# A change to a kernel

A Trainium2 kernel in Tile. Each change is traced through the code before it is run; then its result is given, and at the end why.

## The inputs

From the reference program:

~~~python
D_MODEL = 1024
BATCH = 1
SEQ = 256
DEPTH = 2
CHUNK = 64
N_MEM = 256
ROPE_THETA = 10000.0
LN_EPS = 1e-5
POOL_GROUPS = 4
POOL_GROUP_DIM = 128
POOL_WINDOWS = (2, 4, 8, 16)
POOL_WIDTH = POOL_GROUPS * POOL_GROUP_DIM
ATT_HEADS = 8
ATT_HEAD_DIM = 64
ATT_WIDTH = ATT_HEADS * ATT_HEAD_DIM
IDX_HEADS = 8
IDX_HEAD_DIM = 64
TOPK_MAX = 256
Q_BLOCK = 128
MEM_HEADS = 4
MEM_HEAD_DIM = 128
MEM_WIDTH = MEM_HEADS * MEM_HEAD_DIM
N_BRANCH = 3
BRANCH_WIDTH = 512
IN_WIDTHS = (POOL_WIDTH, ATT_WIDTH, ATT_WIDTH, ATT_WIDTH, IDX_HEADS * IDX_HEAD_DIM,
             IDX_HEAD_DIM, IDX_HEADS, MEM_WIDTH, N_BRANCH * D_MODEL)
D_IN = sum(IN_WIDTHS)
N_EXPERTS = 16
N_GROUPS = 4
EXPERTS_PER_GROUP = N_EXPERTS // N_GROUPS
TOP_K_EXPERTS = 2
GROUP_SCORE_TOPK = 2
D_EXPERT = 512
MOE_BLOCK = 128
DN_ALPHA = (2 * DEPTH) ** 0.25
DN_BETA = (8 * DEPTH) ** -0.25
kernel_name = 'hybrid_pool_dsa_mem_moe_deepnorm'
_drawn_inputs = setup_inputs
def setup_inputs(seed: int = 0) -> dict:
    key = jax.random.key(seed)
    ks = jax.random.split(key, 20)
    f32 = jnp.float32
    nrm = lambda k, shape, scale: jax.random.normal(k, shape, f32) * scale
    return {
        'x': nrm(ks[0], (BATCH, SEQ, D_MODEL), 1.0),
        'mem': nrm(ks[1], (BATCH, N_MEM, D_MODEL), 1.0),
        'positions': jnp.broadcast_to(jnp.arange(SEQ, dtype=jnp.int32)[None], (BATCH, SEQ)),
        'w_in': nrm(ks[2], (DEPTH, D_MODEL, D_IN), D_MODEL ** -0.5),
        'b_in': nrm(ks[3], (DEPTH, D_IN), 0.02),
        'pool_w': nrm(ks[4], (DEPTH, POOL_GROUPS, POOL_GROUP_DIM, POOL_GROUP_DIM), POOL_GROUP_DIM ** -0.5),
        'pool_scale': 1.0 + nrm(ks[5], (DEPTH, POOL_WIDTH), 0.02),
        'w_mem_kv': nrm(ks[6], (DEPTH, D_MODEL, 2 * MEM_WIDTH), D_MODEL ** -0.5),
        'w_br': nrm(ks[7], (DEPTH, N_BRANCH, BRANCH_WIDTH, D_MODEL), DN_BETA * BRANCH_WIDTH ** -0.5),
        'w_out': nrm(ks[8], (DEPTH, D_MODEL, D_MODEL), DN_BETA * D_MODEL ** -0.5),
        'ln1_g': 1.0 + nrm(ks[9], (DEPTH, D_MODEL), 0.02),
        'ln1_b': nrm(ks[10], (DEPTH, D_MODEL), 0.02),
        'w_router': nrm(ks[11], (D_MODEL, N_EXPERTS), D_MODEL ** -0.5),
        'router_bias': nrm(ks[12], (N_EXPERTS,), 0.01),
        'w1': nrm(ks[13], (DEPTH, N_EXPERTS, D_MODEL, D_EXPERT), D_MODEL ** -0.5),
        'w3': nrm(ks[14], (DEPTH, N_EXPERTS, D_MODEL, D_EXPERT), D_MODEL ** -0.5),
        'w2': nrm(ks[15], (DEPTH, N_EXPERTS, D_EXPERT, D_MODEL), DN_BETA * D_EXPERT ** -0.5),
        'ln2_g': 1.0 + nrm(ks[16], (DEPTH, D_MODEL), 0.02),
        'ln2_b': nrm(ks[17], (DEPTH, D_MODEL), 0.02),
    }
def setup_inputs(seed=0):
    import zlib
    import numpy as np
    out = dict(_drawn_inputs(seed))
    spreads = {}
    factors = {'b_in': 3.962, 'pool_scale': 6.046}
    for name, (base, spread) in spreads.items():
        noise = np.random.default_rng([zlib.crc32(name.encode()), seed]).standard_normal(out[name].shape)
        drawn = base * np.exp(spread * noise) if base else spread * noise
        out[name] = __import__('jax').numpy.asarray(drawn.astype(out[name].dtype))
    for name, factor in factors.items():
        out[name] = (out[name] * factor).astype(out[name].dtype)
    return out
~~~

## The kernel

This version passes the check below. Parts that the changes do not touch are left out, as marked.

~~~python
import math
from contextlib import ExitStack
import numpy as np
import concourse.bacc as _bacc
import concourse.bass as bass
import concourse.tile as tile
from concourse import mybir
from concourse.bass_utils import run_bass_kernel_spmd
F32 = mybir.dt.float32
F32R = mybir.dt.float32r
BF = mybir.dt.bfloat16
I32 = mybir.dt.int32
U32 = mybir.dt.uint32
AF = mybir.ActivationFunctionType
OP = mybir.AluOpType
AX = mybir.AxisListType
PSUM = bass.MemoryType.PSUM
D = 1024
T = 256
NL = 2
NE = 16
CAP = 64
ALPHA = float((2 * NL) ** 0.25)
EPS = 1e-5
WINDOWS = (2, 4, 8, 16)
LOOK = 2
BUDGET = (1.8, 1.3)
CREDIT = 2
DELAY = {}
HOOK = None
POOL_EVERY = 3
C_ID, C_RK, C_FIX, C_I4, C_SGN, C_INVF, C_TRI, C_N = 0, 128, 192, 256, 260, 261, 262, 390
P_BC, P_PS, P_LN, P_RB, P_WR, P_N = 0, 90, 98, 162, 178, 306
B_IQ, B_Q, B_K, B_MQ, B_U, B_G, B_IKW, NB = 0, 4, 8, 12, 16, 20, 44, 45
def body(tc, out, xT, xtok, memT, pos, cst, par, pw, vb, lnr, wi, wik, wm, wb, wo, w1, w3, w2):
    nc = tc.nc
    ctx = ExitStack()
    V, S, G = nc.vector, nc.scalar, nc.gpsimd
    ctx.enter_context(tc.manual_schedule())
    cp = ctx.enter_context(tc.tile_pool(name="cp", bufs=1))
    slots = ctx.enter_context(tc.tile_pool(name="slots", bufs=1))
    spl = ctx.enter_context(tc.tile_pool(name="spl", bufs=3))
    sm = ctx.enter_context(tc.tile_pool(name="sm", bufs=2))
    ps = ctx.enter_context(tc.tile_pool(name="ps", bufs=2, space=PSUM))
    def pj(name):
        return ps.tile([128, 512], F32, name=name, tag="pj", bufs=2)
    def at(name):
        return ps.tile([128, 512], F32, name=name, tag="at", bufs=4)
    def tr(name):
        return ps.tile([128, 512], F32, name=name, tag="tr", bufs=2)
    NH = 18
    fl_ = [f"H{i}" for i in range(NH)]
    held = {}
    stream = []
    live = {}
    nxt = [0]
    limit = [0]
    def take(name, shape, dt=F32):
        assert fl_, (name, sorted(held))
        h = fl_.pop(0)
        held[name] = h
        return slots.tile(shape, dt, name=name, tag=h)
    def pump():
        while nxt[0] < len(stream) and fl_ and len(live) < limit[0]:
            key, shape, src = stream[nxt[0]]
            t = take("ck_" + "_".join(map(str, key)), shape)
            nc.sync.dma_start(t, src)
            live[key] = t
            nxt[0] += 1
    def free(*names):
        for n in names:
            fl_.append(held.pop(n))
        pump()
    def ring(n):
        limit[0] = n
        pump()
    def get(*key):
        return live[key]
    def done(*key):
        live.pop(key)
        free("ck_" + "_".join(map(str, key)))
    def plan(l):
        def add(key, src, c):
            stream.append(((l,) + key, [128, src.shape[-1] // c, c], src.rearrange("p (k c) -> p k c", c=c)))
        pos_ = {"iq": 0, "q": 1, "k": 2, "v": 3, "mq": 4, "u": 5}
        order = ("iq", "ikw", "mk", "mv", "q", "k", "v", "u", "mq") if l == 0 else (
            "mk", "mv", "iq", "ikw", "q", "k", "v", "u", "mq")
        for nm in order:
# ... lines 89 to 109 left out
    C = cp.tile([128, C_N], F32, name="C")
    P = cp.tile([128, P_N], F32, name="P")
    xt = cp.tile([128, 2, D], F32, name="xt")
    ident = C[:, C_ID:C_ID + 128]
    wr = P[:, P_WR:P_WR + 128].rearrange("p (k e) -> p k e", e=16)
    tri = cp.tile([128, 128], BF, name="tri")
    ones = cp.tile([128, 128], BF, name="ones")
    onef = cp.tile([1, 128], F32, name="onef")
    half = cp.tile([128, 2], F32, name="half")
    gs8 = cp.tile([128, 2, 8], F32, name="gs8")
    cosT = cp.tile([128, T], F32, name="cosT")
    sinT = cp.tile([128, T], F32, name="sinT")
    def bc1(a, n):
        return a.rearrange("p (o k) -> p o k", o=1).broadcast_to([128, n, a.shape[-1]])
    def bcl(a, n):
        return a.rearrange("p (k o) -> p k o", o=1).broadcast_to([128, a.shape[-1], n])
    def bias(l, b):
        return P[:, P_BC + l * NB + b:P_BC + l * NB + b + 1]
    def ln_col(l, w, k):
        o = P_LN + (l * 4 + w) * 8 + k
        return P[:, o:o + 1]
# ... lines 131 to 133 left out
    chains = []
    flags = {}
    def tick():
        now[0] += 1
        for i in range(2):
            credit[i] = min(credit[i] + BUDGET[i], CREDIT * BUDGET[i])
        run_chains()
    def run_chains(all_=False):
        moved = True
        while moved and (min(credit) > 0 or all_):
            moved = False
            for ch in list(chains):
                if ch[1] is not None and not ch[1]():
                    continue
                ch[1] = None
                lab = (ch[2], ch[3])
                if lab in DELAY and lab not in waited and not all_:
                    waited.add(lab)
                    ch[1] = after(DELAY[lab])
                    moved = True
                    break
                label[0] = lab
                ch[3] += 1
                try:
                    r = next(ch[0])
                except StopIteration:
                    label[0] = None
                    chains.remove(ch)
                    moved = True
                    break
                label[0] = None
                if callable(r):
                    ch[1] = r
                else:
                    credit[0] -= r[0]
                    credit[1] -= r[1]
                moved = True
                break
    label = [None]
    waited = set()
    PE = HOOK(nc.tensor, label) if HOOK else nc.tensor
    def chain(g, name):
        chains.append([g, None, name, 0])
    def flag(*names):
        return lambda: all(n in flags for n in names)
    def after(n):
        t = now[0] + n
        return lambda: now[0] >= t
    deferred = []
    def run_deferred():
        while deferred:
            deferred.pop(0)()
    def unit(view, a, b, fn):
        queue.append((split(view, a, b), fn))
        run_deferred()
        if len(queue) > LOOK:
            step()
    def step():
        (h, lo), fn = queue.pop(0)
        fn(h, lo)
        tick()
    def flush():
        while queue:
            run_deferred()
            step()
        run_deferred()
    def settle():
        stuck = 0
        while chains and stuck < 64:
            n = now[0]
            k = [(len(chains), tuple(c[3] for c in chains))]
            run_chains(True)
            stuck = stuck + 1 if k[0] == (len(chains), tuple(c[3] for c in chains)) else 0
            now[0] += 1
        if chains:
            finish()
    def finish():
        flush()
        while chains:
            n = len(chains)
            run_chains(True)
            now[0] += 1
    def split_x(raw, nm):
        hi = take(nm + "_h", [128, 8, 256], F32R)
        lo = take(nm + "_l", [128, 8, 256], F32R)
        for q in range(4):
            qs = slice(2 * q, 2 * q + 2)
            S.copy(hi[:, qs], raw[:, qs])
            V.tensor_tensor(lo[:, qs], raw[:, qs], hi[:, qs].bitcast(F32), op=OP.subtract)
        return hi, lo
    nsplit = [0]
    def split(view, a, b):
        t = spl.tile([128, 2, 1024], F32R, name="wsp", tag="sp")
        hi = t[:, 0, 0:a * b].rearrange("p (a b) -> p a b", b=b)
        lo = t[:, 1, 0:a * b].rearrange("p (a b) -> p a b", b=b)
        S.copy(hi, view)
        nsplit[0] += 1
        (G if nsplit[0] % POOL_EVERY == 0 else V).tensor_tensor(lo, view, hi.bitcast(F32), op=OP.subtract)
        return hi, lo
    def mm3(p, ah, al, bh, bl, first, last):
        PE.matmul(p, ah, bh, start=first, stop=False)
        PE.matmul(p, ah, bl, start=False, stop=False)
        PE.matmul(p, al, bh, start=False, stop=last)
    def unit_cm(l, nm, i, c, x, evac, m=128, last=False):
        ck = get(l, nm, i)
        def fn(h, lo):
            p = pj(nm)[0:m, 0:256]
            for k in range(8):
                mm3(p, h[:, k], lo[:, k], x[0][:, k], x[1][:, k], k == 0, k == 7)
            evac(p)
        unit(ck[:, :, c * m:(c + 1) * m], 8, m, fn)
        if last:
            done(l, nm, i)
    def units_cm4(l, nm, x, evac):
        for i in range(2):
            for c in range(2):
                def ev(p, b=2 * i + c):
                    evac(b, p)
                    if b == 3:
                        flags[nm] = 1
                unit_cm(l, nm, i, c, x, ev, last=c == 1)
    def units_tm(l, nm, x, evac):
        for hf in range(2):
            ck = get(l, nm, hf)
            box = []
            for u in range(2):
                def fn(h, lo, u=u, hf=hf, box=box):
                    if u == 0:
                        box.extend((at if hf else pj)(nm) for _ in range(2))
                    for i in range(2):
                        for kk in range(4):
                            k = 4 * u + kk
                            xs = slice(i * 128, (i + 1) * 128)
                            mm3(box[i][:, 0:256], x[0][:, k, xs], x[1][:, k, xs], h[:, kk], lo[:, kk], k == 0, k == 7)
                    if u == 1:
                        for i in range(2):
                            evac(i, hf, box[i][:, 0:256])
                        if hf == 1:
                            flags[nm] = 1
                unit(ck[:, 4 * u:4 * u + 4, :], 4, 256, fn)
            done(l, nm, hf)
    def swaps(s, t):
        for a, b in ((0, 32), (32, 0), (64, 96), (96, 64)):
            if a < 64:
                S.copy(s[a:a + 32], t[b:b + 32])
            else:
                V.tensor_copy(s[a:a + 32], t[b:b + 32])
                yield 0.6, 0.9
    def rotate(t, s, nb):
        G.tensor_tensor(s, s, bc1(sinT, nb), op=OP.mult)
        V.tensor_tensor(t, t, bc1(cosT, nb), op=OP.mult)
        yield 0.3 * nb, 0
        yield after(1)
        V.tensor_tensor(t, t, s, op=OP.add)
        yield 0.3 * nb, 0
    def rstd_of(mv):
        ve = sm.tile([128, 2], F32, name="ve", tag="ve")
        y = sm.tile([128, 2], F32, name="yn", tag="yn")
        z = sm.tile([128, 2], F32, name="zn", tag="zn")
        V.tensor_scalar(ve, mv[:, :, 1], EPS, None, op0=OP.add)
        G.tensor_tensor(y, ve, half[:, 0:2], op=OP.pow)
        V.tensor_tensor(z, y, y, op=OP.mult)
        V.tensor_tensor(z, z, ve, op=OP.mult)
        V.tensor_scalar(z, z, -0.5, 1.5, op0=OP.mult, op1=OP.add)
        V.tensor_tensor(y, y, z, op=OP.mult)
        return y
    def load_gb(l, w):
        gb = take("gb", [128, 2, D])
        o = (l * 4 + w) * D
        nc.gpsimd.dma_start(gb, bass.AP(tensor=lnr.tensor, offset=lnr.offset + o, ap=[[0, 128], [D, 2], [1, D]]))
        return gb
    def affine_pool(gb):
        for i in range(2):
            G.tensor_tensor(xt[:, i], xt[:, i], gb[:, 0], op=OP.mult)
            G.tensor_tensor(xt[:, i], xt[:, i], gb[:, 1], op=OP.add)
        free("gb")
    def row_pairs(nm, lhs, rhs, i):
        K = 128 * (i + 1)
        done_ = {}
        def box(h):
            if h % 4 == 0:
                for d in range(2):
                    done_[h + d] = at(nm).rearrange("p (a k) -> p a k", k=256)
                for hh in range(h, h + 4):
                    r = slice((hh % 2) * 64, (hh % 2) * 64 + 64)
                    PE.matmul(done_[h + hh % 2][:, (hh - h) // 2, 0:K], lhs[r, hh // 2, i * 128:(i + 1) * 128], rhs(r, hh),
                              start=True, stop=True)
            return done_[h]
        return box
    def rope_tables(posi):
        ang = sm.tile([128, T], F32, name="ang", tag="e0")
# ... lines 325 to 334 left out
        n = sm.tile([128, T], F32, name="n", tag="e2")
# ... lines 336 to 348 left out
        V.tensor_scalar(n, n, lim, -lim, op0=OP.min, op1=OP.max)
        V.tensor_scalar(sinT, sinT, rc[:, 0:1], None, op0=OP.mult)
        S.activation(cosT, n, AF.Sin)
        flags["rope"] = 1
        yield 1.6, 0.8
    posi = sm.tile([128, T], I32, name="posi", tag="e1")
    nc.sync.dma_start(posi, bass.AP(tensor=pos.tensor, offset=pos.offset, ap=[[0, 128], [1, T]]))
    rc = cp.tile([128, 2], F32, name="rc")
    nc.sync.dma_start(rc, cst[:, C_SGN:C_SGN + 2])
    xraw = take("xraw", [128, 8, 256])
    xv = xT.rearrange("p (k t) -> p k t", t=T)
    for hf in range(2):
        nc.sync.dma_start(xraw[:, 4 * hf:4 * hf + 4], xv[:, 4 * hf:4 * hf + 4])
    ring(1)
    nc.sync.dma_start(P, par)
    ring(2)
    nc.sync.dma_start(C, cst)
    ring(3)
    memraw = take("memraw", [128, 8, 256])
    nc.sync.dma_start(memraw, memT.rearrange("p (k t) -> p k t", t=T))
    ring(8)
    G.memset(ones, 1.0)
    G.memset(onef, 1.0)
    G.memset(half, -0.5)
    G.memset(gs8, -3.0e38)
    list(rope_tables(posi))
    X = {"x": split_x(xraw, "x")}
    free("xraw")
    def tables():
        yield after(3)
        V.tensor_copy(tri, C[:, C_TRI:C_TRI + 128])
        nc.gpsimd.dma_start(xt, xtok.rearrange("p (i d) -> p i d", d=D))
    chain(tables(), "tab")
    for l in range(NL):
        E = {"mem": mem_hl} if l else {}
        def mem_units():
            mem = E["mem"]
            mkv = take("mkv", [128, 2, 4, 256])
            E["mkv"] = mkv
            units_cm4(l, "mk", mem, lambda c, p: S.copy(mkv[:, 0, c], p))
            mvv = mkv[:, 1].rearrange("p (i a) t -> p i (a t)", i=2)
            units_tm(l, "mv", mem, lambda i, hf, p: S.copy(mvv[:, i, hf * 256:(hf + 1) * 256], p))
        if l:
            mem_units()
            finish()
            flags.clear()
            flags["mk"] = flags["mv"] = flags["rope"] = 1
            free("mem_h", "mem_l")
        x = X["x"]
        ring(9)
        vbt = sm.tile([128, 512], F32, name="vbt", tag="vp", bufs=1)
        nc.gpsimd.dma_start(vbt, bass.AP(tensor=vb.tensor, offset=vb.offset + l * 512, ap=[[0, 128], [1, 512]]))
        iqs = take("iqs", [128, 2, 4, 256])
        us = take("us", [128, 2, 4, 256])
        iq, u = iqs[:, 0], us[:, 0]
        ikw = sm.tile([72, 256], F32, name="ikw", tag="e0")
        ikt = sm.tile([128, 2, 256], F32, name="ikt", tag="ikt", bufs=1)
        iw = sm.tile([128, 2, 8], F32, name="iw", tag="iw", bufs=1)
        bmask = [sm.tile([128, 256], F32, name="sc", tag=f"sc{i}", bufs=1) for i in range(2)]
        def c_index():
            yield flag("iq")
            yield from swaps(iqs[:, 1], iq)
            yield flag("ikw", "rope")
            for a in (0, 64):
                V.tensor_copy(ikt[a:a + 64, 0], ikw[0:64])
                V.tensor_copy(ikt[a:a + 32, 1], ikw[32:64])
                V.tensor_copy(ikt[a + 32:a + 64, 1], ikw[0:32])
            yield after(1)
            p = tr("iwt")
            for i in range(2):
                PE.transpose(p[:, i * 8:(i + 1) * 8], ikw[64:72, i * 128:(i + 1) * 128], ident[64:72, 64:72])
            V.tensor_scalar(iw, p[:, 0:16].rearrange("p (i h) -> p i h", h=8), 8.0 ** -0.5, 0.125,
                            op0=OP.mult, op1=OP.mult)
            yield after(1)
            yield from rotate(iq, iqs[:, 1], 4)
            yield after(1)
            yield from rotate(ikt[:, 0:1], ikt[:, 1:2], 1)
            ik = ikt[:, 0]
            yield after(1)
            for i in range(2):
                K = 128 * (i + 1)
                sc = bmask[i]
                box = row_pairs("idx", iq, lambda r, hh: ik[r, 0:K], i)
                for h in (0, 1, 4, 5):
                    p = box(h)
                    rel = sm.tile([128, 2, 256], F32, name="rel", tag="a2", bufs=4)
                    S.activation(rel[:, :, 0:K], p[:, :, 0:K], AF.Relu)
                    yield 0, 0.3 * (i + 1)
                    for a in range(2):
                        hh = h + 2 * a
                        if hh == 0:
                            V.tensor_scalar(sc[:, 0:K], rel[:, a, 0:K], iw[:, i, hh:hh + 1], None, op0=OP.mult)
                        else:
                            V.scalar_tensor_tensor(sc[:, 0:K], rel[:, a, 0:K], iw[:, i, hh:hh + 1], sc[:, 0:K],
                                                   op0=OP.mult, op1=OP.add)
                    yield 0.4 * (i + 1), 0
                V.memset(sc[0:64, K - 64:K], -3.0e38)
                for r in range(8):
                    m8 = sm.tile([128, 8], F32, name="m8", tag="m8")
                    V.max(m8, sc[:, 0:K])
                    V.match_replace(sc[:, 0:K], m8, sc[:, 0:K], -3.3e38)
                    yield 0.4 * (i + 1), 0
                V.tensor_scalar(sc[:, 0:K], sc[:, 0:K], float(np.float32(-3.3e38)), -1.0e30,
                                op0=OP.not_equal, op1=OP.mult)
            flags["idx"] = 1
        def c_rot():
            yield flag("q")
            if l == 0:
                free("mem_h", "mem_l")
            yield from swaps(us[:, 1], q)
            yield flag("k")
            yield from rotate(q, us[:, 1], 4)
            yield from swaps(us[:, 1], k_)
            yield after(2)
            yield from rotate(k_, us[:, 1], 4)
            yield after(1)
            flags["rot"] = 1
        def c_att():
# ... lines 467 to 469 left out
            for i in range(2):
                K = 128 * (i + 1)
                nk = i + 1
                mx = sm.tile([128, 8], F32, name="mx", tag="mx")
                nm = sm.tile([128, 8], F32, name="nm", tag="nm")
                su = sm.tile([128, 8], F32, name="su", tag="su")
# ... lines 476 to 519 left out
        def c_mem():
# ... lines 521 to 529 left out
            for i in range(2):
                ts_ = slice(i * 128, (i + 1) * 128)
                mx = sm.tile([128, 4], F32, name="mmx", tag="mmx")
                nm = sm.tile([128, 4], F32, name="mnm", tag="mnm")
                su = sm.tile([128, 4], F32, name="msu", tag="msu")
                for h2 in range(2):
                    p = at("ms").rearrange("p (a k) -> p a k", k=256)
                    for a in range(2):
                        h = 2 * h2 + a
                        PE.matmul(p[:, a], mq[:, h, ts_], mk[:, h], start=True, stop=True)
                    hs = slice(2 * h2, 2 * h2 + 2)
                    V.tensor_reduce(mx[:, hs], p, axis=AX.X, op=OP.max)
                    V.tensor_scalar(nm[:, hs], mx[:, hs], -msc, None, op0=OP.mult)
                    for a in range(2):
                        h = 2 * h2 + a
# ... lines 545 to 548 left out
                for h in range(4):
                    V.tensor_scalar(pp[:, h], pp[:, h], su[:, h:h + 1], None, op0=OP.mult)
                yield 0.9, 0
                yield after(2)
                for h in range(0, 4, 2):
                    p = tr("mtr")
# ... lines 555 to 559 left out
                    yield 0, 0.5
                yield after(1)
                for h in range(4):
                    p = tr("mav")
                    for b in range(2):
                        PE.matmul(p[:, 0:128], mvv[:, b, h * 128:(h + 1) * 128], pTv[:, h, b], start=b == 0, stop=b == 1)
                    S.copy(memo[:, 0, h, ts_], p[:, 0:128])
                    V.tensor_tensor(memo[:, 1, h, ts_], p[:, 0:128], memo[:, 0, h, ts_].bitcast(F32), op=OP.subtract)
                    yield 0.2, 0.2
            free("mp", "mkv", "vm")
            flags["memo"] = 1
        def c_pool():
            yield flag("u")
            pwt = sm.tile([128, 4, 128], F32, name="pwt", tag="vp", bufs=1)
            nc.gpsimd.dma_start(pwt, pw[l].rearrange("p (g e) -> p g e", e=128))
            pl = take("pl", [128, 2, 4, 256], F32R)
            E["pl"] = pl
            pab = take("pab", [128, 2, 4, 256])
            cur = u
            for g in range(4):
                dst = pab[:, g % 2]
                w = WINDOWS[g] // 2
                V.tensor_copy(dst[:, g:4, 0:w], cur[:, g:4, 0:w])
                V.tensor_tensor(dst[:, g:4, w:T], cur[:, g:4, w:T], cur[:, g:4, 0:T - w], op=OP.add)
                yield 0.3 * (4 - g), 0
                cur = dst
            for g in range(4):
                a = pab[:, g % 2, g]
                V.tensor_tensor(a[:, 0:16], a[:, 0:16], C[:, C_FIX + 16 * g:C_FIX + 16 * g + 16], op=OP.mult)
                V.scalar_tensor_tensor(u[:, g], a, 1.0 / WINDOWS[g], u[:, g], op0=OP.mult, op1=OP.subtract)
                yield 0.5, 0
            yield after(1)
            for g in range(4):
                a = pab[:, g % 2, g]
                p = tr("pm")[:, 0:256]
                PE.matmul(p, pwt[:, g], u[:, g], start=True, stop=True)
                o = P_PS + l * 4 + g
                V.tensor_scalar(a, p, P[:, o:o + 1], None, op0=OP.mult)
                S.copy(pl[:, 0, g], a)
                V.tensor_tensor(pl[:, 1, g], a, pl[:, 0, g].bitcast(F32), op=OP.subtract)
                yield 1.0, 0.3
            free("us", "pab")
            flags["pl"] = 1
        for nm, g in (("idx", c_index()), ("rot", c_rot()), ("att", c_att()), ("mem", c_mem()), ("pool", c_pool())):
            chain(g, nm + str(l))
        def ev_bias(t, b0):
            return lambda c, p: S.activation(t[:, c], p, AF.Identity, bias=bias(l, b0 + c))
        units_cm4(l, "iq", x, ev_bias(iq, B_IQ))
        def ev(p):
            S.activation(ikw, p, AF.Identity, bias=bias(l, B_IKW)[0:72])
            flags["ikw"] = 1
# ... lines 611 to 619 left out
        units_cm4(l, "q", x, ev_bias(q, B_Q))
        ring(3)
        units_cm4(l, "k", x, ev_bias(k_, B_K))
        units_tm(l, "v", x, lambda i, hf, p: V.tensor_tensor(
            vv[:, i, hf * 256:(hf + 1) * 256], p, vbt[:, hf * 256:(hf + 1) * 256], op=OP.add))
        E["dsa"] = take("dsa", [128, 2, 4, 256], F32R)
        E["pp"] = take("pp", [128, 8, 256])
        E["pT"] = take("pT", [128, 2048])
        units_cm4(l, "u", x, ev_bias(u, B_U))
        units_cm4(l, "mq", x, ev_bias(mq, B_MQ))
        gt = {}
        def c_sig():
            yield flag("att", "memo")
            for b in range(0, 24, 4):
                yield lambda: "raw" + str(b + 3) in flags or "sig" in flags
                n = len([c for c in range(b, b + 4) if "raw" + str(c) in flags])
                if n:
                    t = gt[b // 8][:, b % 8:b % 8 + n]
                    S.activation(t, t, AF.Sigmoid)
                    yield 0, 0.3 * n
                if n < 4:
                    break
        chain(c_sig(), f"sig{l}")
        for gi in range(12):
            n = gi // 4
            if gi % 4 == 0:
                gt[n] = take(f"g{n}", [128, 8, 256])
            for c in range(2):
                def ev(p, b=2 * gi + c):
                    raw = "att" not in flags or "memo" not in flags
                    S.activation(gt[b // 8][:, b % 8], p, AF.Identity if raw else AF.Sigmoid, bias=bias(l, B_G + b))
                    flags["raw" + str(b) if raw else "sig"] = 1
                unit_cm(l, "g", gi, c, x, ev, last=c == 1)
        settle()
        mg = []
        def begin_wb():
            free("x_h", "x_l")
            mg.extend(take("mg_" + a, [128, 8, 256], F32R) for a in "hl")
            ring(9)
            return load_gb(l, 0)
        brs = (E["pl"], E["dsa"], E["memo"])
        for c in range(8):
            ck = get(l, "wb", c)
            box = {}
            def wb_mm(h, lo, n, k0):
                p = (pj("wb") if n < 2 else tr("wb"))[:, 0:256]
                for k in range(4):
                    mm3(p, h[:, k0 + k], lo[:, k0 + k], brs[n][:, 0, k], brs[n][:, 1, k], k == 0, k == 3)
                return p
            def fa(h, lo, c=c, box=box):
                if c == 0:
                    E["gb"] = begin_wb()
                m = sm.tile([128, 256], F32, name="m", tag="e0")
                m2 = sm.tile([128, 256], F32, name="m2", tag="e2")
                box["m"], box["m2"] = m, m2
                p = wb_mm(h, lo, 0, 0)
                V.tensor_tensor(m, p, gt[0][:, c], op=OP.mult)
                p = wb_mm(h, lo, 1, 4)
                V.tensor_tensor(m2, p, gt[1][:, c], op=OP.mult)
                (V if c == 7 else G).tensor_tensor(m, m, m2, op=OP.add)
            def fb(h, lo, c=c, box=box):
                m = box["m"]
                m3 = sm.tile([128, 256], F32, name="m3", tag="e1")
                p = wb_mm(h, lo, 2, 0)
                V.tensor_tensor(m3, p, gt[2][:, c], op=OP.mult)
                V.tensor_tensor(m, m, m3, op=OP.add)
                def fin():
                    S.copy(mg[0][:, c], m)
                    V.tensor_tensor(mg[1][:, c], m, mg[0][:, c].bitcast(F32), op=OP.subtract)
                deferred.append(fin)
# ... lines 690 to 692 left out
        st = sm.tile([128, 2, 4, 6], F32, name="st", tag="st")
        po = {}
        for g, kq in ((0, 0), (1, 0), (0, 1), (1, 1), (2, 0), (2, 1), (3, 0), (3, 1)):
            ck = get(l, "wo", g)
            def fo(h, lo, g=g, kq=kq):
# ... lines 698 to 705 left out
                if kq == 1:
                    for i in range(2):
                        xs = xt[:, i, g * 256:(g + 1) * 256]
                        V.scalar_tensor_tensor(xs, xs, ALPHA, po[g][i][:, 0:256], op0=OP.mult, op1=OP.add)
                        V.bn_stats(st[:, i, g], xs)
            unit(ck[:, 4 * kq:4 * kq + 4], 4, 256, fo)
            if kq == 1:
                done(l, "wo", g)
        flush()
        free("g0", "g1", "g2", "dsa", "memo", "pl")
        ring(13)
        free("mg_h", "mg_l")
        mv = sm.tile([128, 2, 2], F32, name="mvar", tag="mvar")
        for i in range(2):
            V.bn_aggr(mv[:, i], st[:, i])
        y = rstd_of(mv)
        nh = [take("nh_h", [128, 2, D], F32R), take("nh_l", [128, 2, D], F32R)]
        for i in range(2):
            V.tensor_scalar(xt[:, i], xt[:, i], mv[:, i, 0:1], y[:, i:i + 1], op0=OP.subtract, op1=OP.mult)
        wrg = sm.tile([128, 8, 16], F32, name="wrg", tag="wrg", bufs=1)
        crow = sm.tile([1, 16], F32, name="crow", tag="crow", bufs=1)
# ... lines 727 to 731 left out
        V.tensor_copy(crow, p[0:1, 0:16])
        nT = take("nT", [128, 8, 256])
        for k2 in range(4):
            p = tr("xtr") if k2 % 2 == 0 else pj("xtr")
            for i in range(2):
                for kk in range(2):
                    k = 2 * k2 + kk
                    PE.transpose(p[:, kk * 256 + i * 128:kk * 256 + (i + 1) * 128],
                                 xt[:, i, k * 128:(k + 1) * 128], ident)
            dst = nT[:, 2 * k2:2 * k2 + 2].rearrange("p k t -> p (k t)")
            if k2 % 2 == 0:
                S.copy(dst, p)
            else:
                V.tensor_copy(dst, p)
        for i in range(2):
            S.copy(nh[0][:, i], xt[:, i])
        lg = tr("rt")
        for i in range(2):
# ... lines 750 to 754 left out
        def rt(shape, name, dt=F32):
            return sm.tile(shape, dt, name=name, tag="r_" + name, bufs=1)
# ... lines 757 to 807 left out
        PT, PQ = {}, {}
        def onehot(qd):
            Pq = sm.tile([128, 2, 256], F32R, name="Pq", tag="a2", bufs=4)
            PQ[qd] = Pq
            for i in range(2):
                V.tensor_tensor(Pq[:, i].rearrange("p (e r) -> p e r", r=64), bc1(C[:, C_RK:C_RK + 64], 4),
                                bcl(rkm[:, i, 4 * qd:4 * qd + 4], 64), op=OP.is_equal)
        def gather(qd):
            Pq = PQ[qd]
            for c in range(8):
                o = (tr("gx") if c % 2 == 0 else pj("gx"))[:, 0:256]
                for i in range(2):
                    for hl in range(2):
                        PE.matmul(o, nh[hl][:, i, c * 128:(c + 1) * 128], Pq[:, i],
                                  start=i == 0 and hl == 0, stop=i == 1 and hl == 1)
                if c % 2 == 0:
                    S.activation(xg[:, c], o, AF.Identity, bias=ln_col(l, 1, c), scale=ln_col(l, 0, c))
                else:
                    V.tensor_scalar(xg[:, c], o, ln_col(l, 0, c), ln_col(l, 1, c), op0=OP.mult, op1=OP.add)
        def gates_moe():
            tmp = rt([128, 2, 16], "tmp")
            V.tensor_tensor(tmp, mb, sco, op=OP.mult)
            ws = rt([128, 2], "ws")
            V.tensor_reduce(ws, tmp, axis=AX.X, op=OP.add)
            V.reciprocal(ws, ws)
            V.tensor_tensor(Gt, tmp, bcl(ws, 16), op=OP.mult)
            V.scalar_tensor_tensor(Go, rkv[:, 0:2], float(CAP), Gt, op0=OP.is_ge, op1=OP.mult)
            cm = rt([128, 1], "cm")
            V.tensor_reduce(cm, rkv[:, 2], axis=AX.X, op=OP.max)
            V.tensor_scalar(fl, cm[0:1], float(CAP), None, op0=OP.is_gt)
        def placement(qd):
            Pq = PQ.pop(qd)
# ... lines 840 to 850 left out
                for i in range(2):
                    PE.transpose(p[:, jj * 256 + i * 128:jj * 256 + (i + 1) * 128],
                                 Pq[:, i, jj * 128:(jj + 1) * 128].bitcast(F32), ident)
            t = sm.tile([128, 2, 256], F32R, name="PT", tag="a2", bufs=4)
            V.tensor_copy(t, p.rearrange("p (j t) -> p j t", t=256))
            PT[qd] = t
        def overflow():
            v_ = nc.values_load(fl[0:1, 0:1], min_val=0, max_val=1)
            with tc.If(v_ > 0):
                xo = spl.tile([128, 8, 256], F32, name="xo", tag="sp")
                for k in range(8):
                    p = tr("oxt")
                    for i in range(2):
                        PE.matmul(p[:, i * 128:(i + 1) * 128], nh[0][:, i, k * 128:(k + 1) * 128].bitcast(F32),
                                  ident, start=True, stop=False)
                        PE.matmul(p[:, i * 128:(i + 1) * 128], nh[1][:, i, k * 128:(k + 1) * 128].bitcast(F32),
                                  ident, start=False, stop=True)
                    V.tensor_scalar(xo[:, k], p[:, 0:256], ln_col(l, 0, k), ln_col(l, 1, k), op0=OP.mult, op1=OP.add)
                for e in range(NE):
                    yo = [at("yo") for _ in range(4)]
                    for f in range(4):
                        wt = spl.tile([128, 2, 8, 128], F32, name="wt", tag="sp")
                        fs = slice(f * 128, (f + 1) * 128)
                        nc.sync.dma_start(wt[:, 0], w1[l, e].rearrange("p (k c) -> p k c", c=512)[:, :, fs])
                        nc.sync.dma_start(wt[:, 1], w3[l, e].rearrange("p (k c) -> p k c", c=512)[:, :, fs])
                        w2t = spl.tile([128, 2048], F32, name="w2t", tag="sp")
                        nc.sync.dma_start(w2t[:, 0:1024], w2[l, e].rearrange("p (k c) -> p k c", c=1024)[:, f])
                        ph = [pj("oh1"), pj("oh3")]
                        for w in range(2):
                            for k in range(8):
                                PE.matmul(ph[w][:, 0:256], wt[:, w, k], xo[:, k], start=k == 0, stop=k == 7)
                        ht = w2t[:, 1024:1280]
                        S.activation(ht, ph[0][:, 0:256], AF.Silu)
                        V.tensor_tensor(ht, ht, ph[1][:, 0:256], op=OP.mult)
                        for i in range(2):
                            for hf in range(2):
                                PE.matmul(yo[2 * i + hf], ht[:, i * 128:(i + 1) * 128], w2t[:, hf * 512:(hf + 1) * 512],
                                          start=f == 0, stop=f == 3)
                    for i in range(2):
                        for hf in range(2):
                            xs = xt[:, i, hf * 512:(hf + 1) * 512]
                            V.scalar_tensor_tensor(xs, yo[2 * i + hf], Go[:, i, e:e + 1], xs, op0=OP.mult, op1=OP.add)
        st2 = sm.tile([128, 2, 2, 6], F32, name="st2", tag="st")
        def combine(j, yt, stats=False):
            for i in range(2):
                for hf in range(2):
                    p = tr("cb")
                    for hl in range(2):
                        PE.matmul(p, PT[j // 2][:, j % 2, i * 128:(i + 1) * 128], yt[:, hl, hf], start=hl == 0, stop=hl == 1)
                    xs = xt[:, i, hf * 512:(hf + 1) * 512]
                    if j == 0:
                        V.scalar_tensor_tensor(xs, xs, ALPHA, p, op0=OP.mult, op1=OP.add)
                    else:
                        V.tensor_tensor(xs, xs, p, op=OP.add)
                    if stats:
                        V.bn_stats(st2[:, i, hf], xs)
        onehot(0)
        gather(0)
        affine_pool(E["gb"])
        ring(15)
        gates_moe()
        onehot(1)
        prev = None
        for j in range(NE // 2):
            qd, jj = j // 2, j % 2
            if j == NE // 2 - 1 and l + 1 < NL:
                mem_hl = split_x(get(l + 1, "memraw", 0), "mem")
                done(l + 1, "memraw", 0)
                ring(8)
            if j == NE // 2 - 2:
                free("nh_h", "nh_l")
            if j == 1:
                combine(*prev)
                prev = None
                overflow()
            eA, eB = 2 * j, 2 * j + 1
            hp = {}
            hs = spl.tile([128, 4, 512], F32, name="hs", tag="sp")
            for nm in ("w1", "w3"):
                p = at("h" + nm)
                for hh in range(2):
                    for kk in range(4):
                        k = 4 * hh + kk
                        for a, e in ((0, eA), (1, eB)):
                            o = jj * 128 + a * 64
                            PE.matmul(p[a * 64:(a + 1) * 64], xg[:, k, o:o + 64], get(l, nm, e, hh)[:, kk],
                                      start=k == 0, stop=k == 7)
# ... lines 938 to 940 left out
                if nm == "w1":
                    S.activation(hs[:, 0], p, AF.Silu)
            V.tensor_tensor(hs[:, 1], hs[:, 0], hp["w3"], op=OP.mult)
            if jj == 0:
                placement(qd)
            if prev is not None:
                combine(*prev)
            if jj == 1 and qd < 3:
                gather(qd + 1)
                if qd < 2:
                    onehot(qd + 2)
            if j == NE // 2 - 1:
                free("xg")
            p = tr("ht")
            for f in range(4):
                PE.transpose(p[:, f * 128:(f + 1) * 128], hs[:, 1, f * 128:(f + 1) * 128], ident)
            S.copy(hs[:, 2], p)
            hT = hs[:, 2].rearrange("p (f s) -> p f s", s=128)
            yp = [pj("y"), pj("y")]
            for f in range(4):
                for hf in range(2):
                    for a, e in ((0, eA), (1, eB)):
                        PE.matmul(yp[hf][a * 64:(a + 1) * 64], hT[:, f, a * 64:(a + 1) * 64],
                                  get(l, "w2", e, f // 2)[:, f % 2, hf * 512:(hf + 1) * 512], start=f == 0, stop=f == 3)
                if f % 2 == 1:
                    done(l, "w2", eA, f // 2)
                    done(l, "w2", eB, f // 2)
            yt = spl.tile([128, 2, 2, 512], F32R, name="yt", tag="sp")
            for hf in range(2):
                S.activation(yt[:, 0, hf], yp[hf], AF.Copy, scale=gsl[:, j:j + 1])
                V.scalar_tensor_tensor(yt[:, 1, hf], yp[hf], gsl[:, j:j + 1], yt[:, 0, hf].bitcast(F32),
                                       op0=OP.mult, op1=OP.subtract)
            prev = (j, yt)
        if l + 1 == NL:
            gb = load_gb(l, 2)
        last_yt = prev[1]
        def tail_stats():
            combine(NE // 2 - 1, last_yt, True)
            mv2 = sm.tile([128, 2, 2], F32, name="mvar2", tag="mvar")
            for i in range(2):
                V.bn_aggr(mv2[:, i], st2[:, i])
            return mv2
        if l + 1 < NL:
            def next_x(l=l):
                mv2 = tail_stats()
                gb = load_gb(l, 2)
                yield 4.8, 0
                y2 = rstd_of(mv2)
                for i in range(2):
                    V.tensor_scalar(xt[:, i], xt[:, i], mv2[:, i, 0:1], y2[:, i:i + 1], op0=OP.subtract, op1=OP.mult)
                yield 2.6, 0
                xr = take("xraw", [128, 8, 256])
                hi = take("x_h", [128, 8, 256], F32R)
                lo = take("x_l", [128, 8, 256], F32R)
                for k in range(8):
                    p, o = tr("xtr"), 0
                    for i in range(2):
                        PE.transpose(p[:, o + i * 128:o + (i + 1) * 128], xt[:, i, k * 128:(k + 1) * 128], ident)
                    if k % 2 == 0:
                        S.activation(xr[:, k], p[:, o:o + 256], AF.Identity, bias=ln_col(l, 3, k), scale=ln_col(l, 2, k))
                    else:
                        V.tensor_scalar(xr[:, k], p[:, o:o + 256], ln_col(l, 2, k), ln_col(l, 3, k), op0=OP.mult, op1=OP.add)
                        qs = slice(k - 1, k + 1)
                        S.copy(hi[:, qs], xr[:, qs])
                        V.tensor_tensor(lo[:, qs], xr[:, qs], hi[:, qs].bitcast(F32), op=OP.subtract)
                        yield 0.9, 0.9
                X["x"] = (hi, lo)
                free("xraw")
                affine_pool(gb)
            chain(next_x(), "nx")
        else:
            mv2 = tail_stats()
            y2 = rstd_of(mv2)
            for i in range(2):
                for hf in range(2):
                    xs = xt[:, i, hf * 512:(hf + 1) * 512]
                    V.scalar_tensor_tensor(xs, xs, mv2[:, i, 0:1], gb[:, 0, hf * 512:(hf + 1) * 512], op0=OP.subtract, op1=OP.mult)
                    V.scalar_tensor_tensor(xs, xs, y2[:, i:i + 1], gb[:, 1, hf * 512:(hf + 1) * 512], op0=OP.mult, op1=OP.add)
                    nc.sync.dma_start(out[0, i * 128:(i + 1) * 128, hf * 512:(hf + 1) * 512], xs)
    ctx.close()
def constants():
    c = np.zeros((128, C_N), np.float32)
# ... lines 1023 to 1031 left out
    c[:, C_INVF] = inv[p % 32]
    c[:, C_TRI:C_TRI + 128] = p[:, None] < p[None, :]
    return c
def kmajor(w):
    return np.ascontiguousarray(w.reshape(-1, 128, w.shape[-1]).transpose(1, 0, 2)).reshape(128, -1)
def kernel(x, mem, positions, w_in, b_in, pool_w, pool_scale, w_mem_kv, w_br, w_out, ln1_g, ln1_b,
           w_router, router_bias, w1, w3, w2, ln2_g, ln2_b):
    A = lambda a: np.asarray(a)
    x, mem, w_in, b_in = A(x), A(mem), A(w_in), A(b_in)
    w_mem_kv, w_br, w_out, w1, w3, w2 = A(w_mem_kv), A(w_br), A(w_out), A(w1), A(w3), A(w2)
    segs = {"iq": 2048, "q": 512, "k": 1024, "v": 1536, "mq": 2632, "u": 0}
    starts = [segs[n] + 256 * i for n in ("iq", "q", "k", "v", "mq", "u") for i in range(2)]
# ... lines 1044 to 1076 left out
    aps = {n: nc.dram_tensor(n, a.shape, mybir.dt.from_np(a.dtype), kind="ExternalInput").ap() for n, a in arr.items()}
    o = nc.dram_tensor("out_0_dram", (1, T, D), F32, kind="ExternalOutput").ap()
# ... lines 1079 to 1083 left out
~~~

## The check

Each version is built for the chip and then run in the instruction-level simulator with its race detector on. The run must end, and the outputs must be finite and agree with the reference within bounds. A version can fail by a data race, a semaphore race, a deadlock, NaN or inf, wrong values, a read of memory that it has not written, or a refusal by the build. The simulator fills memory that was never written with NaN and refuses most reads of bytes that still belong to an earlier tile. Tile gives a tile its slot at its first write; tiles of one tag take their slots in the order in which the code first writes them, while other ready work may be reordered; a deadlock over slots is found when the kernel is built.

## Change 1, to the kernel above

~~~diff
--- before.py
+++ after.py
@@ -39,7 +39,7 @@
     ctx.enter_context(tc.manual_schedule())
     cp = ctx.enter_context(tc.tile_pool(name="cp", bufs=1))
     slots = ctx.enter_context(tc.tile_pool(name="slots", bufs=1))
-    spl = ctx.enter_context(tc.tile_pool(name="spl", bufs=3))
+    spl = ctx.enter_context(tc.tile_pool(name="spl", bufs=1))
     sm = ctx.enter_context(tc.tile_pool(name="sm", bufs=2))
     ps = ctx.enter_context(tc.tile_pool(name="ps", bufs=2, space=PSUM))
     def pj(name):
@@ -48,7 +48,7 @@
         return ps.tile([128, 512], F32, name=name, tag="at", bufs=4)
     def tr(name):
         return ps.tile([128, 512], F32, name=name, tag="tr", bufs=2)
-    NH = 18
+    NH = 20
     fl_ = [f"H{i}" for i in range(NH)]
     held = {}
     stream = []
@@ -207,9 +207,9 @@
             now[0] += 1
         if chains:
             finish()
-    def finish():
+    def finish(upto=None):
         flush()
-        while chains:
+        while chains and upto not in flags:
             n = len(chains)
             run_chains(True)
             now[0] += 1
@@ -223,7 +223,11 @@
         return hi, lo
     nsplit = [0]
     def split(view, a, b):
-        t = spl.tile([128, 2, 1024], F32R, name="wsp", tag="sp")
+        r = nsplit[0] % 3
+        if r == 2:
+            t = slots.tile([128, 2, 1024], F32R, name="wsp", tag=held["sp3"])
+        else:
+            t = spl.tile([128, 2, 1024], F32R, name="wsp", tag=f"sp{r}")
         hi = t[:, 0, 0:a * b].rearrange("p (a b) -> p a b", b=b)
         lo = t[:, 1, 0:a * b].rearrange("p (a b) -> p a b", b=b)
         S.copy(hi, view)
@@ -379,8 +383,14 @@
         V.tensor_copy(tri, C[:, C_TRI:C_TRI + 128])
         nc.gpsimd.dma_start(xt, xtok.rearrange("p (i d) -> p i d", d=D))
     chain(tables(), "tab")
+    def begin_layer(l):
+        take("sp3", [128, 2048])
+        aux = take("aux", [128, 2048])
+        nc.gpsimd.dma_start(aux[:, 1024:1536], bass.AP(tensor=vb.tensor, offset=vb.offset + l * 512, ap=[[0, 128], [1, 512]]))
+        nc.gpsimd.dma_start(aux[:, 1536:2048], pw[l])
+        return aux
     for l in range(NL):
-        E = {"mem": mem_hl} if l else {}
+        E = {"mem": mem_hl, "aux": next_aux} if l else {"aux": begin_layer(0)}
         def mem_units():
             mem = E["mem"]
             mkv = take("mkv", [128, 2, 4, 256])
@@ -390,21 +400,21 @@
             units_tm(l, "mv", mem, lambda i, hf, p: S.copy(mvv[:, i, hf * 256:(hf + 1) * 256], p))
         if l:
             mem_units()
-            finish()
+            finish("x")
             flags.clear()
             flags["mk"] = flags["mv"] = flags["rope"] = 1
             free("mem_h", "mem_l")
         x = X["x"]
         ring(9)
-        vbt = sm.tile([128, 512], F32, name="vbt", tag="vp", bufs=1)
-        nc.gpsimd.dma_start(vbt, bass.AP(tensor=vb.tensor, offset=vb.offset + l * 512, ap=[[0, 128], [1, 512]]))
+        aux = E["aux"]
+        vbt = aux[:, 1024:1536]
         iqs = take("iqs", [128, 2, 4, 256])
         us = take("us", [128, 2, 4, 256])
         iq, u = iqs[:, 0], us[:, 0]
         ikw = sm.tile([72, 256], F32, name="ikw", tag="e0")
-        ikt = sm.tile([128, 2, 256], F32, name="ikt", tag="ikt", bufs=1)
+        ikt = aux[:, 0:512].rearrange("p (a t) -> p a t", t=256)
         iw = sm.tile([128, 2, 8], F32, name="iw", tag="iw", bufs=1)
-        bmask = [sm.tile([128, 256], F32, name="sc", tag=f"sc{i}", bufs=1) for i in range(2)]
+        bmask = [aux[:, 512 + 256 * i:768 + 256 * i] for i in range(2)]
         def c_index():
             yield flag("iq")
             yield from swaps(iqs[:, 1], iq)
@@ -570,8 +580,7 @@
             flags["memo"] = 1
         def c_pool():
             yield flag("u")
-            pwt = sm.tile([128, 4, 128], F32, name="pwt", tag="vp", bufs=1)
-            nc.gpsimd.dma_start(pwt, pw[l].rearrange("p (g e) -> p g e", e=128))
+            pwt = aux[:, 1536:2048].rearrange("p (g e) -> p g e", e=128)
             pl = take("pl", [128, 2, 4, 256], F32R)
             E["pl"] = pl
             pab = take("pab", [128, 2, 4, 256])
@@ -653,7 +662,7 @@
         settle()
         mg = []
         def begin_wb():
-            free("x_h", "x_l")
+            free("x_h", "x_l", "aux")
             mg.extend(take("mg_" + a, [128, 8, 256], F32R) for a in "hl")
             ring(9)
             return load_gb(l, 0)
@@ -712,8 +721,8 @@
             if kq == 1:
                 done(l, "wo", g)
         flush()
-        free("g0", "g1", "g2", "dsa", "memo", "pl")
-        ring(13)
+        free("g0", "g1", "g2", "dsa", "memo", "pl", "sp3")
+        ring(15)
         free("mg_h", "mg_l")
         mv = sm.tile([128, 2, 2], F32, name="mvar", tag="mvar")
         for i in range(2):
@@ -857,7 +866,7 @@
         def overflow():
             v_ = nc.values_load(fl[0:1, 0:1], min_val=0, max_val=1)
             with tc.If(v_ > 0):
-                xo = spl.tile([128, 8, 256], F32, name="xo", tag="sp")
+                xo = spl.tile([128, 8, 256], F32, name="xo", tag="sp0")
                 for k in range(8):
                     p = tr("oxt")
                     for i in range(2):
@@ -869,19 +878,19 @@
                 for e in range(NE):
                     yo = [at("yo") for _ in range(4)]
                     for f in range(4):
-                        wt = spl.tile([128, 2, 8, 128], F32, name="wt", tag="sp")
+                        wt = spl.tile([128, 2, 8, 128], F32, name="wt", tag="sp1")
                         fs = slice(f * 128, (f + 1) * 128)
                         nc.sync.dma_start(wt[:, 0], w1[l, e].rearrange("p (k c) -> p k c", c=512)[:, :, fs])
                         nc.sync.dma_start(wt[:, 1], w3[l, e].rearrange("p (k c) -> p k c", c=512)[:, :, fs])
-                        w2t = spl.tile([128, 2048], F32, name="w2t", tag="sp")
-                        nc.sync.dma_start(w2t[:, 0:1024], w2[l, e].rearrange("p (k c) -> p k c", c=1024)[:, f])
                         ph = [pj("oh1"), pj("oh3")]
                         for w in range(2):
                             for k in range(8):
                                 PE.matmul(ph[w][:, 0:256], wt[:, w, k], xo[:, k], start=k == 0, stop=k == 7)
-                        ht = w2t[:, 1024:1280]
+                        ht = sm.tile([128, 256], F32, name="ht", tag="e0")
                         S.activation(ht, ph[0][:, 0:256], AF.Silu)
                         V.tensor_tensor(ht, ht, ph[1][:, 0:256], op=OP.mult)
+                        w2t = spl.tile([128, 1024], F32, name="w2t", tag="sp1")
+                        nc.sync.dma_start(w2t, w2[l, e].rearrange("p (k c) -> p k c", c=1024)[:, f])
                         for i in range(2):
                             for hf in range(2):
                                 PE.matmul(yo[2 * i + hf], ht[:, i * 128:(i + 1) * 128], w2t[:, hf * 512:(hf + 1) * 512],
@@ -907,7 +916,7 @@
         onehot(0)
         gather(0)
         affine_pool(E["gb"])
-        ring(15)
+        ring(17)
         gates_moe()
         onehot(1)
         prev = None
@@ -925,7 +934,7 @@
                 overflow()
             eA, eB = 2 * j, 2 * j + 1
             hp = {}
-            hs = spl.tile([128, 4, 512], F32, name="hs", tag="sp")
+            hs = spl.tile([128, 4, 512], F32, name="hs", tag="sp0")
             for nm in ("w1", "w3"):
                 p = at("h" + nm)
                 for hh in range(2):
@@ -965,7 +974,10 @@
                 if f % 2 == 1:
                     done(l, "w2", eA, f // 2)
                     done(l, "w2", eB, f // 2)
-            yt = spl.tile([128, 2, 2, 512], F32R, name="yt", tag="sp")
+            if j == NE // 2 - 1:
+                yt = take("yt", [128, 2, 2, 512], F32R)
+            else:
+                yt = spl.tile([128, 2, 2, 512], F32R, name="yt", tag="sp1")
             for hf in range(2):
                 S.activation(yt[:, 0, hf], yp[hf], AF.Copy, scale=gsl[:, j:j + 1])
                 V.scalar_tensor_tensor(yt[:, 1, hf], yp[hf], gsl[:, j:j + 1], yt[:, 0, hf].bitcast(F32),
@@ -983,6 +995,7 @@
         if l + 1 < NL:
             def next_x(l=l):
                 mv2 = tail_stats()
+                free("yt")
                 gb = load_gb(l, 2)
                 yield 4.8, 0
                 y2 = rstd_of(mv2)
@@ -1006,7 +1019,13 @@
                         yield 0.9, 0.9
                 X["x"] = (hi, lo)
                 free("xraw")
-                affine_pool(gb)
+                flags["x"] = 1
+                for i in range(2):
+                    for o, op in ((0, OP.mult), (1, OP.add)):
+                        yield after(4)
+                        G.tensor_tensor(xt[:, i], xt[:, i], gb[:, o], op=op)
+                free("gb")
+            next_aux = begin_layer(l + 1)
             chain(next_x(), "nx")
         else:
             mv2 = tail_stats()
~~~

### Trace

1. Hunks in order.
   - `spl` goes to `bufs=1`; `NH` goes 18 to 20.
   - `finish` gains `upto`.
   - `split` rotates over `sp0`, `sp1` and the slot of `held["sp3"]`.
   - `begin_layer` takes `sp3` and `aux` and starts two DMAs into `aux`.
   - `E` carries `aux`; layer 1 calls `finish("x")`.
   - `vbt`, `ikt`, `bmask`, `pwt` become slices of `aux`; the `vp`, `ikt`, `sc0`, `sc1` tags go.
   - `begin_wb` frees `aux`; `sp3` is freed after the later `flush()`; the rings become 15 and 17.
   - `overflow` uses `sp0`, `sp1` and `e0`.
   - `hs` is on `sp0`, `yt` on `sp1`, the last `yt` in a slot that `next_x` frees.
   - The affine step of `next_x` is spread over four `after(4)` waits.

2. Space. `slots` grows 16384 bytes, `spl` falls 24576 to 16384, `sm` loses 2048+2048+1024+1024. The net is +2048.
   - Printed `cp`: 1560+1224+8192+256+256+512+8+64+1024+1024+8 = 14128.
   - `slots` 163840 and `spl` 16384 bring it to 194352.
   - Printed `sm`: `e0`-`e2` 6144, `a2` 8192, `wrg` 512, `st` 384, the three `rstd_of` tags 192, the six `mx`-like tags 384, `iw`, `m8`, `mvar`, `crow` 256, `tmp`, `ws`, `cm` 192: 16256 with 32-byte rounding.
   - Sum: 210608 against about 208 KiB, leaving about 2,200 for `rt` tiles and others in left-out lines. Visible uses (`mb`, `sco`, `rkm`, `Gt`, `Go`, `fl`, `gsl`) need about 0.6 KiB. The exact total cannot be formed, so a risk stays here.

3. Split rotation. `r = nsplit[0] % 3` is read before the increment: `sp0`, `sp1`, `sp3`, `sp0`. `unit` appends, and steps when three are queued. At split 4, unit 1's `fn` has already been emitted by `step()`, so the `sp0` tile has its last reader ahead of the new writer. The middle trips repeat this; `flush` empties the queue. Do three live tiles ever need one slot? No, the queue is FIFO and the period is three.

4. Is `held["sp3"]` present at each split? Layer 0 takes it before any unit; it is freed after `flush()` following `wo`; `begin_layer(l + 1)` takes it again before `mem_units`. `split_x` does not call `split`. The tile made by `take("sp3", ...)` is never written, so it never gains a slot; the `wsp` tiles on that tag are the first writers. After the free, the next chunk on that tag follows all matmuls that read `wsp`.

5. `aux` slices: 0:512 `ikt`, 512:768 and 768:1024 `bmask`, 1024:1536 `vbt`, 1536:2048 `pwt`; they are disjoint and F32. `pw[l]` was formerly rearranged as `p (g e)` with e=128 into `[128, 4, 128]`, so it is `[128, 512]` and matches. `vbt` and `pwt` are written by DMA through `aux` itself, so their readers depend on them. `ikt` is filled by the three `tensor_copy` lines for both 64-row halves, and `sc` starts with the `hh == 0` write. GpSimd reads `ikt` in SBUF, which is legal.

6. Release of `aux`. `begin_wb` runs inside `fa` of c=0, after `settle()` has emptied the chains and after all earlier units in the FIFO. `c_att`'s and `c_pool`'s readers are therefore emitted already. Layer 1's `aux` is freed the same way, from its own name.

7. `hs` and `yt` with one buffer each. In trip j, `combine(*prev)` reads `yt` of j-1 before the new `yt` is written; `hs` of j-1 is last read by the `yp` matmuls of j-1. Trip 0: `hs` on `sp0`, `yt` on `sp1`. Trip 1: `combine(0)`, then `overflow`, then `hs`. Trip 7: `combine(6)` precedes `take("yt")`. `last_yt` must survive the next layer's splits, and it does: it has its own slot, freed only after `tail_stats()`. Each reuse is closed by emission order.

8. `overflow`. `xo` holds `sp0` throughout. `wt` on `sp1` is read by the `ph` matmuls, and only then is `w2t` written on `sp1`. The yo matmuls precede the next `wt`. If `w2t` were still above the `ph` loop, `wt` would be read after its successor; the diff moved it below. `ht` `[128, 256]` on `e0` serves 128-column slices as before.

9. Slot counts. Start: `x_h`, `x_l`, `memraw`, `sp3`, `aux`, nine chunks is 14 of 20; formerly 12 of 18. At routing, `ring(15)` with `nh_h`, `nh_l`, `nT` is 18, plus `gb` 19, plus `xg` (taken in unseen lines) at most 20, as 18 of 18 before. MoE: 17+`xg`+2 = 20. j=6 frees `nh`; j=7 takes `mem_h`, `mem_l` to fill 20. By `take("yt")`, `xg` and twelve chunks are gone, with `ring(8)`: 8 chunks plus `mem` 2 plus `yt`, 11. `begin_layer(1)` gives 13; with `yt` freed and `gb`, `xraw`, `x_h`, `x_l`, `mkv` taken it is 17. `fl_` is not empty in any count here.

10. `finish("x")`. `next_x` sets `X["x"]` and frees `xraw` before `flags["x"] = 1`, so the return always has a new `x`. If the chain got that far within `flush()`, the loop is skipped and `X["x"]` is equally set. `flags.clear()` removes the mark, and nothing later waits on it. With `upto=None`, `None not in flags` keeps the old meaning.

11. The deferred affine. Is `xt` read before it ends? The transposes that feed `xr` are emitted before it. The next reader is `fo`, after `settle()`, which drains `nx`. `gb` stays held about 16 ticks, up to roughly the `dsa`, `pp`, `pT` takes: x 2, `mkv`, `iqs`, `us`, `gb`, `sp3`, `aux`, those three, a probable `v` tile and five chunks come to 17 of 20. Takes in left-out lines 611-619 and in `c_mem` are not seen. `load_gb(l, 0)` reuses the name only after the drain. The `o`/`op` loop variables are used in the same loop trip and in no closure, so no late binding.

12. PSUM tags are untouched. GpSimd order: `aux` DMAs wait on PE readers of old chunks already emitted, so no cycle forms. The Trainium skill says that a DMA's full semaphore count marks landed data; Tile adds those waits for `vbt` and `pwt`.

13. Forecast: no ordering or slot fault was found. The riskiest new access is `last_yt` read during layer 1's splits, closed by `yt = take("yt", ...)` with `free("yt")` after `tail_stats()`. What remains is the narrow SBUF margin of step 2 and slots taken in unseen lines. A pass is expected.

Verdict before the run: it passes the check (chance of passing: 80 in 100).

### Result

The version passed the check.

## Why change 1 passed

A near version deadlocked:

~~~text
DeadlockException: Deadlock detected!
Tile wsp_6422 (needed by I-6423, InstTensorCopy from kernel.py::233) is waiting for a slot of tag 'sp1' of pool 'spl' (bufs=1); all of that tag's slots are held by yt_6409.
Tile cb_6466 (needed by I-6467, InstMatmult from kernel.py::908) is waiting for a slot of tag 'tr' of pool 'ps' (bufs=2); all of that tag's slots are held by cb_6456, cb_6461.
Tile ck_1_v_0_6684 (needed by I-6685, InstDMACopy from kernel.py::67) is waiting for a slot of tag 'H15' of pool 'slots' (bufs=1); all of that tag's slots are held by ck_1_mk_0_6293.
If the tiles on a line above must be live at the same time, raise bufs= for their tag or give some of them another tag.
[cut]
~~~

From that version to this one:

~~~diff
--- before.py
+++ after.py
@@ -975,5 +975,8 @@
                     done(l, "w2", eA, f // 2)
                     done(l, "w2", eB, f // 2)
-            yt = spl.tile([128, 2, 2, 512], F32R, name="yt", tag="sp1")
+            if j == NE // 2 - 1:
+                yt = take("yt", [128, 2, 2, 512], F32R)
+            else:
+                yt = spl.tile([128, 2, 2, 512], F32R, name="yt", tag="sp1")
             for hf in range(2):
                 S.activation(yt[:, 0, hf], yp[hf], AF.Copy, scale=gsl[:, j:j + 1])
@@ -993,4 +996,5 @@
             def next_x(l=l):
                 mv2 = tail_stats()
+                free("yt")
                 gb = load_gb(l, 2)
                 yield 4.8, 0
~~~

The place most likely to break is the last `yt` of layer 0. `chain(next_x(), "nx")` only registers the generator. `combine(NE // 2 - 1, last_yt, True)` runs when `tick()` or `finish` first drives it. Before that, `mem_units()` calls `unit`, which splits at once and steps only when `len(queue) > LOOK`, so three splits are written first. The rotation has period three, so one of them lands on `sp1`.

In the near version `yt` sits on `sp1` too. The message shows `wsp_6422` waiting for `yt_6409`, whose remaining readers are the combine matmuls, and `cb_6466` waiting for `tr` slots held by `cb_6456` and `cb_6461`. The link between them is likely the Vector queue: an `sp1` split has `r == 1`, so its subtraction goes to `V`. It waits for the hi copy I-6423, and the `xt` updates that would release the `tr` slots stand behind it. The `H15` line is likely a consequence.

`yt = take("yt", [128, 2, 2, 512], F32R)` gives that tile its own slot, and `free("yt")` comes after the combine's reads have been written. The deciding rule, from the message and the code: a one-buffer tag is safe when its old tile's readers, and the work that those readers wait for, are issued ahead of any work that waits for the new tile.

On a chip. No chip run of this version is shown, and a pass in the simulator leaves that open.

The trace in hindsight. One sentence is false: step 9 says "`fl_` is not empty in any count here", but its own counts of 20 of 20 leave `fl_` empty. That does no harm, since no printed `take` follows while all 20 are held. Step 7 decided it: `yt` "has its own slot, freed only after `tail_stats()`", which step 13 named as the riskiest access. The trace did not run the three splits that precede the first `tick()`, nor the cycle they close in the near version; its message shows the `sp1` and `tr` waits, and the V link between them is inferred from the code. Recounted: sm 16256 holds, but step 2 left cp unrounded at 14128; with the 32-byte rounding it used for `sm`, cp is 14208, the sum 210688 and the margin about 2,100. The pass settles the doubt of step 2 about space and that of step 11 about slots. Step 2's `rt` sizes, step 9's `xg`, and step 11's `v` tile, five chunks and unseen takes rested on left-out lines or guesses.

To carry over. When a tile read by a deferred generator shares a one-buffer tag with prefetching code, count how many new tiles are written before the generator first runs. Check that none takes that tag ahead of the old tile's last read.
